# A change to a kernel

A Trainium2 kernel in raw Bass. Each change is traced through the code before it is run; then its result is given, and at the end why.

## The inputs

From the reference program:

~~~python
D_MODEL = 1024
BATCH = 1
SEQ = 256
DEPTH = 1
MEM_LEN = 256
EPS = 1e-6
S5_WIDTH = 512
S5_GROUP = 16
S5_GROUPS = S5_WIDTH // S5_GROUP
S5_STATE = 64
SGU_WIDTH = 1024
SGU_HEADS = 8
SGU_HEAD_DIM = SGU_WIDTH // SGU_HEADS
CHUNK = 128
XATTN_HEADS = 4
XATTN_HEAD_DIM = D_MODEL // XATTN_HEADS
D_FF = ((8 * D_MODEL // 3 + 255) // 256) * 256
OFF_U = S5_WIDTH
OFF_V = OFF_U + SGU_WIDTH
OFF_GA = OFF_V + SGU_WIDTH
OFF_GB = OFF_GA + D_MODEL
IN_COLS = OFF_GB + D_MODEL
DEPTH_2 = 2
GRID_W = 64
CTX_LEN = 256
HEAD_DIM = 64
BRANCH_WIDTH = D_MODEL // 2
FOURIER_GROUP_DIM = 64
FOURIER_GROUPS = BRANCH_WIDTH // FOURIER_GROUP_DIM
CONV_WIDTH = BRANCH_WIDTH
CONV_KERNEL = 31
GQA_Q_HEADS = BRANCH_WIDTH // HEAD_DIM
GQA_GROUP = 4
GQA_KV_HEADS = GQA_Q_HEADS // GQA_GROUP
DIFF_QK_DIM = HEAD_DIM
DIFF_V_DIM = 2 * HEAD_DIM
DIFF_HEADS = BRANCH_WIDTH // DIFF_V_DIM
N_BRANCH = 4
FFN_HIDDEN = -(-8 * D_MODEL // (3 * 256)) * 256
ROPE_BASE = 10000.0
Q_BLOCK = 128
LN_EPS = 1e-5
def setup_inputs(seed=0):
    out = dict(first_inputs(seed))
    for name, value in second_inputs(seed + 1).items():
        if name != "x":
            out[name + "_2"] = value
    return out
def setup_inputs(seed=0):
    import zlib
    import numpy as np
    out = dict(_drawn_inputs(seed))
    spreads = {}
    factors = {'mix_norm_g': 4.762,
     's5_lam_re': 8.0,
     's5_lam_im': 3.506,
     's5_log_step': 3.547,
     's5_b_re': 4.925,
     's5_b_im': 4.935,
     's5_c_re': 4.946,
     's5_c_im': 4.872,
     'sgu_ln_g': 8.0,
     'sgu_ln_b': 8.0,
     'sgu_bias': 7.574,
     'xattn_norm_g': 8.0,
     'mem_norm_g': 8.0,
     'ffn_norm_g': 3.892,
     'norm_mix_2': 8.0,
     'conv_b_2': 8.0,
     'conv_ln_g_2': 8.0,
     'conv_ln_b_2': 8.0,
     'q_norm_2': 8.0,
     'k_norm_2': 8.0,
     'lam_q1_2': 4.222,
     'lam_k1_2': 3.076,
     'lam_q2_2': 3.802,
     'lam_k2_2': 5.47,
     'diff_norm_2': 8.0,
     'norm_ffn_2': 6.851,
     'final_norm_2': 2.904}
    for name, (base, spread) in spreads.items():
        noise = np.random.default_rng([zlib.crc32(name.encode()), seed]).standard_normal(out[name].shape)
        drawn = base * np.exp(spread * noise) if base else spread * noise
        out[name] = __import__('jax').numpy.asarray(drawn.astype(out[name].dtype))
    for name, factor in factors.items():
        out[name] = (out[name] * factor).astype(out[name].dtype)
    return out
~~~

## The kernel

This version passes the check below. Parts that the changes do not touch are left out, as marked.

~~~python
from contextlib import ExitStack
import concourse.bass as bass
from concourse import mybir
import numpy as np
F32 = mybir.dt.float32
F32R = mybir.dt.float32r
ALU = mybir.AluOpType
ACT = mybir.ActivationFunctionType
AX = mybir.AxisListType
P = 128
T = 256
D = 1024
# ... lines 13 to 29 left out
UNIT = 2048
RAW = 4
REST = 2
# ... lines 33 to 36 left out
    at = 0
# ... lines 38 to 44 left out
NVEC = _place_columns()
FFN_BEHIND = {"c0": ("", "c0"), "x1": ("x1",)}
def schedule():
    s = [("glu", 1), ("gate_a", 4), ("proj_a", 2), ("gate_b", 4), ("proj_b", 4),
         ("out", 4), ("mem_q", 4), ("mem_o", 4)]
    def feed_forward(pre):
        return [(pre + "ffn_up", 22), (pre + "ffn_down", 11)]
    for p in ("c0", "x0", "c1", "x1"):
        if p == "c1":
            s += [(p + "kv", 1), (p + "dk", 2)] + feed_forward("x0") + [(p + "dv", 2)]
        else:
            s += [(p + k, n) for k, n in (
                ("conv_u", 2), ("conv_g", 2), ("four", 2), ("q", 2), ("kv", 1), ("dq", 2), ("dk", 2), ("dv", 2),
                ("gate0", 4), ("proj0", 2), ("gate1", 4), ("proj1", 2), ("gate3", 4), ("proj3", 2),
                ("gate2", 4), ("proj2", 2), ("out", 4))]
        for pre in FFN_BEHIND.get(p, ()):
            s += feed_forward(pre)
    return s
ROW_KIND = ("proj_a", "ffn_down")
BANKS = {"proj0": ((0, 1), (2, 3)), "gate1": ((0,), (1,), (2,), (0,)), "proj1": ((1, 2), (0, 1)),
         "gate3": ((2,), (0,), (1,), (2,)), "proj3": ((0, 1), (2, 0)), "gate2": ((1,), (2,), (0,), (1,)),
         "proj2": ((2, 3), (0, 1))}
BRANCHES = ("0", "1", "3", "2")
def row_kind(name):
    return name in ROW_KIND or name[2:] in ROW_KIND
FIRST, COUNT, BANK_USES, BANK_AFTER, UNIT_USES = {}, {}, {}, {}, {}
def _number_units():
    at, uses = 0, [0] * 4
    for name, n in schedule():
        FIRST[name], COUNT[name], BANK_USES[name] = at, n, list(uses)
        at += n
        if name[2:] in BANKS:
            for k, banks in enumerate(BANKS[name[2:]]):
                UNIT_USES[name, k] = [(b, uses[b]) for b in banks]
                uses = [x + (b in banks) for b, x in enumerate(uses)]
        elif row_kind(name):
            uses = [x + 1 for x in uses]
        elif name == "glu":
            uses = [uses[0] + 1, uses[1] + 1, uses[2], uses[3]]
        else:
            uses = [x + (n - b + 3) // 4 for b, x in enumerate(uses)]
        BANK_AFTER[name] = list(uses)
    return at
UNITS = _number_units()
def early_order():
    fill = [("zu", 0), ("zu", 1)] + [(name, k) for name in ("mem_k", "mem_v", "zv") for k in range(4)] + [("zu", 2), ("zu", 3)]
    start = [("ada", 0), ("ada", 1), ("xa", 0), ("xa", 1), ("ada", 2), ("ada", 3)]
    scan, a = [], 4
    for b, n in enumerate((4, 3, 3, 4, 3, 3, 4, 4)):
        ada = [("ada", a + i) for i in range(n)]
        scan.append((fill[2 * b:2 * b + 1] + ada[:n - 2] + (fill[2 * b + 1:2 * b + 2] if b < 7 else []), ada[n - 2:]))
        a += n
    return start, scan, fill[-1:]
EARLY_START, EARLY_SCAN, EARLY_END = early_order()
EARLY = EARLY_START + [x for parts in EARLY_SCAN for part in parts for x in part] + EARLY_END
EARLY_AT = {x: i for i, x in enumerate(EARLY)}
DENSE_AT = {x: i for i, x in enumerate([x for x in EARLY if x[0] != "ada"])}
def early_slot(i):
    return (i + 4 - len(EARLY) % 4) % 4
EARLY_LANDED = [sum(early_slot(i) == slot for i in range(len(EARLY))) for slot in range(4)]
MID = range(32, 40)
FILL_ADA = range(40, 48)
MID_BEFORE = {("gate_a", 2): (0,), ("proj_a", 1): (1,), ("gate_b", 1): (2,), ("gate_b", 3): (3,), ("proj_b", 2): (4,),
# ... lines 108 to 113 stand in the diff
    def plus(self, k):
        return Unit(self.first + k, self.turn)
    def count(self, k=0):
        return self.first + 4 * self.turn + k
    def quarter(self):
        return self.first // 4 + 1 + EARLY_LANDED[self.first % 4] + self.turn
def build(nc, t, out, consts):
    ctx = ExitStack()
    with ctx:
        def sb(name, shape, dt=F32):
            return ctx.enter_context(nc.sbuf_tensor(name, shape, dt))
        def sem(name):
            return ctx.enter_context(nc.semaphore(name))
        raw = sb("raw", [P, RAW, UNIT])
        over = ExitStack()
        with over:
            s5h = over.enter_context(nc.sbuf_tensor("s5h", [P, 8192], F32))
        w_high = sb("w_high", [P, RAW, UNIT], F32R)
        over = ExitStack()
        with over:
            s5z = over.enter_context(nc.sbuf_tensor("s5z", [P, 4096], F32))
        w_rest = sb("w_rest", [P, REST, UNIT], F32R)
        ahead_of_n = sb("ahead_of_n", [P, 48])
        over = ExitStack()
        with over:
            n_mem = over.enter_context(nc.sbuf_tensor("n_mem", [P, DC, T], F32))
            n_x = over.enter_context(nc.sbuf_tensor("n_x", [P, DC, T], F32))
        n_high = sb("n_high", [P, DC, T], F32R)
        n_rest = sb("n_rest", [P, DC, T], F32R)
        behind_n = sb("behind_n", [P, 208])
        over = ExitStack()
        with over:
            hx = over.enter_context(nc.sbuf_tensor("hx", [P, DC, T], F32))
            hc = over.enter_context(nc.sbuf_tensor("hc", [P, DC, T], F32))
# ... lines 148 to 153 stand in the diff
        kv_r = sb("kv_r", [P, 5632], F32R)
        ident = sb("ident", [P, P])
        dft64 = sb("dft64", [P, 2 * P])
        rope = sb("rope", [P, 2, T])
        over = ExitStack()
        with over:
            ada_rows = over.enter_context(nc.sbuf_tensor("ada_rows", [P, LAYERS, P], F32))
        qd_r = sb("qd_r", [P, T], F32R)
        b_ada = sb("b_ada", [P, LAYERS, 48])
        swap = sb("swap", [P, P])
        dup = sb("dup", [P, 2, P])
        pair_ones = sb("pair_ones", [P, P])
        ones = sb("ones", [P, P])
        masks = sb("masks", [P, 4])
        cols = sb("cols", [P, NVEC])
        cols2 = sb("cols2", [P, 6])
        tapc = sb("tapc", [P, LAYERS, TAPS * HC])
        mod = sb("mod", [P, LAYERS, 96])
        modg = sb("modg", [P, LAYERS, 2, 2, DC])
        silu_c = sb("silu_c", [P, DC, 2])
        flat = sb("flat", [P, 3])
        lam = sb("lam", [P, LAYERS, 8])
        stats = sb("stats", [P, 2, 8])
        soft = sb("soft", [P, 4, 4])
        q_scale = behind_n[:, 0:16].rearrange("p (a h) -> p a h", a=2)
        rstd = sb("rstd", [P, T])
        m = sb("m", [P, DC, T])
        gate = sb("gate", [P, DC, T])
        rope_sign = behind_n[:, 16:17]
        halves = [m[:, 0:HC, :], m[:, HC:DC, :]]
        over = ExitStack()
        with over:
            hid_high = over.enter_context(nc.sbuf_tensor("hid_high", [P, FC, T], F32R))
            hid_rest = over.enter_context(nc.sbuf_tensor("hid_rest", [P, FC, T], F32R))
        over = ExitStack()
        with over:
            b_high = over.enter_context(nc.sbuf_tensor("b_high", [P, HC, T], F32R))
            again = ExitStack()
            with again:
                b_sq = again.enter_context(nc.sbuf_tensor("b_sq", [P, HC, T], F32))
            b_rest = over.enter_context(nc.sbuf_tensor("b_rest", [P, HC, T], F32R))
            again = ExitStack()
            with again:
                work = again.enter_context(nc.sbuf_tensor("work", [P, 9216], F32))
            work_r = over.enter_context(nc.sbuf_tensor("work_r", [P, 9216], F32R))
        over = ExitStack()
        with over:
            b_land = over.enter_context(nc.sbuf_tensor("b_land", [P, 2048], F32))
        over = ExitStack()
        with over:
            s5w = over.enter_context(nc.sbuf_tensor("s5w", [P, 11264], F32))
        dft256 = work[:, 0:1024].rearrange("p (s l k) -> p s l k", s=2, l=2)
        conv_in = work[:, 1024:1024 + HC * (T + 2 * PAD)].rearrange("p (c t) -> p c t", c=HC)
        acc = work[:, 2176:3200].rearrange("p (c t) -> p c t", c=HC)
        qk = work[:, 3200:4480].rearrange("p (c t) -> p c t", c=HC + 1)
        dq = work[:, 4480:5504].rearrange("p (c t) -> p c t", c=HC)
        t1 = work[:, 5504:6784].rearrange("p (c t) -> p c t", c=HC + 1)
        t2 = work[:, 6784:8064].rearrange("p (c t) -> p c t", c=HC + 1)
        oT = work[:, 8064:9088].rearrange("p (c t) -> p c t", c=HC)
        og = work[:, 0:1024].rearrange("p (c t) -> p c t", c=HC)
        zu = work[:, 0:2048].rearrange("p (c t) -> p c t", c=DC)
        zv = work[:, 2048:4096].rearrange("p (a n) -> p a n", a=2)
        o_mem = work[:, 2048:4096].rearrange("p (c t) -> p c t", c=DC)
        out_high, out_rest = (work_r[:, i:i + 2048].rearrange("p (c t) -> p c t", c=DC) for i in (0, 2048))
# ... lines 218 to 250 left out
        tab_c = [s5a(0).rearrange(q4, r=4), s5a(2).rearrange(q4, r=4)]
        tab_s = [s5a(1).rearrange(q4, r=4), s5a(3).rearrange(q4, r=4)]
        yb_high, yb_rest = hid_high[:, 0:DC, :], work_r[:, 2048:4096].rearrange("p (c t) -> p c t", c=DC)
        zset = [(m[:, 0:4, :], gate[:, 0:4, :], s5a(4).rearrange(q4, r=4), s5a(5).rearrange(q4, r=4)),
                [s5z[:, 1024 * i:1024 * (i + 1)].rearrange(q4, r=4) for i in range(4)]]
        z_re, z_im = m[:, 4:8, :], gate[:, 4:8, :]
        BT = s5w[:, 0:2048].rearrange("p (i n k) -> p i n k", i=2, n=8)
        CT = s5w[:, 6144:8192].rearrange("p (i n k) -> p i n k", i=2, n=8)
        powers = s5h[:, 6144:8192].rearrange("p (i h n k) -> p i h n k", i=2, h=2, n=TILES)
        lo_c, hi_c, lo_s, hi_s = (powers[:, i, h] for i in range(2) for h in range(2))
        s5c = kv[:, 5120:5280].rearrange("p (i n) -> p i n", i=5)
        doubled = kv[:, 4096:4608].rearrange("p (i k h n) -> p i k h n", i=2, k=4, h=2)
        squared = kv[:, 4608:4672].rearrange("p (i n) -> p i n", i=2)
        xaT, xaR, yT = hc[:, 0:4, :], hc[:, 4:8, :], hc[:, 4:8, :]
        bblk = s5z[:, 0:2048].rearrange("p (i n g c) -> p i n g c", i=2, n=TILES, g=2)
        braw = s5z[:, 2048:3072].rearrange("p (i n c) -> p i n c", i=2, n=TILES)
        bbar = s5z[:, 3072:4096].rearrange("p (i n c) -> p i n c", i=2, n=TILES)
        btmp = work[:, 8192:8704].rearrange("p (n c) -> p n c", n=TILES)
        craw = work[:, 4096:5120].rearrange("p (i n k) -> p i n k", i=2, n=8)
        cblk = work[:, 6144:8192].rearrange("p (i n g k) -> p i n g k", i=2, n=8, g=2)
        rows = s5h[0:TILES, 4096:4096 + 16 * P].rearrange("p (i k) -> p i k", i=16)
        L = ctx.enter_context(nc.psum_tensor("L", [P, 4, 512], F32))
        M = ctx.enter_context(nc.psum_tensor("M", [P, 4, 512], F32))
        score_bank = (M[:, 0, :], M[:, 1, :])
        turned_bank = (M[:, 2, :], L[:, 3, :])
        head_bank = M[:, 3, :]
        landed = [sem(f"landed{i}") for i in range(RAW)]
        high_ready, rest_ready, unit_done = sem("high_ready"), sem("rest_ready"), sem("unit_done")
        early_done, early_out = sem("early_done"), sem("early_out")
        ident_in, x_in, mem_in, ctx_in, masks_in, rows_in, braw_in, craw_in = [
            sem(x) for x in ("ident_in", "x_in", "mem_in", "ctx_in", "masks_in", "rows_in", "braw_in", "craw_in")]
        params_turned, params_out, tokens_turned, blocks_turned, blocks_out, mod_turned, sgu_turned, sgu_w_out = [
            sem(x) for x in ("params_turned", "params_out", "tokens_turned", "blocks_turned", "blocks_out", "mod_turned",
                             "sgu_turned", "sgu_w_out")]
        s5_pow, n_again_high, n_again = sem("s5_pow"), sem("n_again_high"), sem("n_again")
        x_out, s5_cblk, s5_add, ln_centred = sem("x_out"), sem("s5_cblk"), sem("s5_add"), sem("ln_centred")
        mid_in = [sem(f"mid_in{i}") for i in range(2)]
        fill_in = [sem(f"fill_in{i}") for i in range(2)]
        mid_done, fill_done, late_rows_in = sem("mid_done"), sem("fill_done"), sem("late_rows_in")
        bank_free = [sem(f"bank_free{i}") for i in range(4)]
        consts_in, params_in = sem("consts_in"), sem("params_in")
        sgu_in, dft_in, lam_in = sem("sgu_in"), sem("dft_in"), sem("lam_in")
        flats_set, dve_step, act_step, pool_step = sem("flats_set"), sem("dve_step"), sem("act_step"), sem("pool_step")
        turned, turned_out = sem("turned"), sem("turned_out")
        sq_ready, sum_ready, ms_ready, root_ready, scaled, n_high_ready, n_ready = [
            sem(x) for x in ("sq_ready", "sum_ready", "ms_ready", "root_ready", "scaled", "n_high_ready", "n_ready")]
        ada_row, ada_rows_in, mod_ready = sem("ada_row"), sem("ada_rows_in"), sem("mod_ready")
        silu_ready = sem("silu_ready")
        s5_act_in, s5_act, s5_coef_rows, s5_coef, s5_blk, s5_tab = [
            sem(x) for x in ("s5_act_in", "s5_act", "s5_coef_rows", "s5_coef", "s5_blk", "s5_tab")]
        s5_bt, s5_bu, s5_rot, s5_scan, s5_w, s5_y, s5_yout, xa_ready = [
            sem(x) for x in ("s5_bt", "s5_bu", "s5_rot", "s5_scan", "s5_w", "s5_y", "s5_yout", "xa_ready")]
        gelu_y, branch_ready, glu_sig, merged = [
            sem(x) for x in ("gelu_y", "branch_ready", "glu_sig", "merged")]
        ln_sum, ln_sq, ln_root, ln_ready, sgu_mm, sgu_out, m_split = [
            sem(x) for x in ("ln_sum", "ln_sq", "ln_root", "ln_ready", "sgu_mm", "sgu_out", "m_split")]
        h_ready, q_ready, k_ready, v_ready, scores, neg_max, expd, probs, probs_T, probs_T_high, attended, o_ready = [
            sem(x) for x in ("h_ready", "q_ready", "k_ready", "v_ready", "scores", "neg_max", "expd", "probs",
                             "probs_T", "probs_T_high", "attended", "o_ready")]
        probs_T_rest, op_high, op_rest = sem("probs_T_rest"), sem("op_high"), sem("op_rest")
        up_act, hid_ready = sem("up_act"), sem("hid_ready")
        z_ready, four1, four1c, four2 = sem("z_ready"), sem("four1"), sem("four1c"), sem("four2")
        conv_a, conv_sig, conv_step, conv_st, conv_stc, conv_root, conv_n = [
            sem(x) for x in ("conv_a", "conv_sig", "conv_step", "conv_st", "conv_stc", "conv_root", "conv_n")]
# ... lines 315 to 320 stand in the diff
        on_sq, on_sum, on_ms, on_root = sem("on_sq"), sem("on_sum"), sem("on_ms"), sem("on_root")
        lam_dot, lam_exp = sem("lam_dot"), sem("lam_exp")
        stored, spilled, restored = sem("stored"), sem("spilled"), sem("restored")
        block = ctx.enter_context(nc.Block())
        def col(name, c, n=1):
            return cols[:, COLS[name] + c:COLS[name] + c + n]
        def each_unit(eng, name, body, start=0):
            first, n = FIRST[name] + start, COUNT[name] - start
            turns = 0 if name.endswith("ffn_down") else n // 4
            if turns > 1:
                with eng.Fori(0, turns) as i:
                    for k in range(4):
                        body(Unit(first + k, i), start + 4 * i + k, k)
            else:
                turns = 0
            for k in range(4 * turns, n):
                body(Unit(first + k), start + k, start + k)
        def uses(name, k, turn=0):
            return BANK_USES[name][k % 4] + k // 4 + turn
        def split_high(act, u):
            act.wait_ge(landed[u.first % 4], 16 * u.quarter())
            if u.first >= 4:
                act.wait_ge(unit_done, u.count(-3))
            else:
                act.wait_ge(s5_y, 8)
# ... lines 346 to 353 stand in the diff
            if u.first + 3 < last:
                split_high(act, u.plus(3))
        def ahead_rest(dve, u, last):
            if u.first + 1 < last:
                split_rest(dve, u.plus(1))
        PASSES = (("c0", 0, 1), ("x0", 0, 0), ("c1", 1, 1), ("x1", 1, 0))
        NORM_H = {0: 1, 1: 2, 3: 4, 5: 6, 7: 8}
        RESTORED = {4: 16, 8: 32}
        NORM_OF = {"c0": 3, "x0": 7, "c1": 8, "x1": 11}
        FFN_NORM = {"": 4, "c0": 5, "x0": 9, "x1": 12}
        BEFORE_NORM = {2: "out", 6: "ffn_down", 9: "x0out", 11: "x0ffn_down", 12: "x1out", 13: "x1ffn_down"}
        OPEN_NORMS = (2, 12)
        NORMS_BEHIND = {"mem": (3,), "c0gqa": (4, 5, 6, 7), "x0gqa": (8, 9), "x1gqa": (12,)}
        NEXT_NORM = {"": 5, "c0": 7, "x0": 10}
        LAST_ALONE = OPEN_NORMS + (11,)
        OUT_NORM = {"c0": 4, "x0": 8}
        FULL_OF = {"c0": 0, "x0": 1, "x1": 2}
        ROPE_OF = {"x0": 0, "x1": 1}
        HID_OF = {"": 0, "c0": 1, "x0": 2, "x1": 3}
        NUM_OF = {p[0]: i for i, p in enumerate(PASSES)}
        DVE_CHUNKS = HC
        CONV_STEPS = HC + DVE_CHUNKS * (TAPS - 1)
        SCALED = [DC * k for k in range(14)]
        NREADY = {k: DC * i for i, k in enumerate((2, 3, 4, 5, 7, 8, 9, 10, 11, 12))}
        NHIGH, NHIGH_EVENTS = {}, {}
        count = 0
        for x in ("yb", "merged", 2, "o_mem", 3, "c0", 4, 5, 7, "x0", 8, 9, 10, 11, "x1", 12):
            if isinstance(x, int):
                NHIGH[x] = count
                count += DC
            else:
                NHIGH_EVENTS[x] = count
                count += 4
        y1 = work[:, 5504:7552].rearrange("p (c a k) -> p c a k", c=HC, a=2)
        def after(name, b):
            return BANK_AFTER[name][b]
        def evacuated(eng, name):
            for b in range(4):
                eng.wait_ge(bank_free[b], after(name, b))
        def multiplied(eng, name):
            eng.wait_ge(unit_done, FIRST[name] + COUNT[name])
        FILL = {"mem": (), "diff": (("gate1", 0, 4), ("proj1", 0, 1)),
                "gqa": (("proj1", 1, 2), ("gate3", 0, 4), ("proj3", 0, 2), ("gate2", 0, 2))}
        AHEAD = {"mem": 0, "diff": 0, "gqa": 4}
        def fill_units(key):
            return [(key[:2] + name, k) for name, k0, k1 in FILL[kind_of(key)] for k in range(k0, k1)]
        def quarters_at(key, i):
            units, ahead, n = fill_units(key), AHEAD[kind_of(key)], len(TASKS[key])
            spread = 4 * len(units) - ahead
            at = range(ahead) if i < 0 else range(ahead + spread * i // n, ahead + spread * (i + 1) // n)
            return [units[x // 4] + (x % 4,) for x in at]
        def ended_at(key, i):
            return [(name, k) for name, k, q in quarters_at(key, i) if q == 3]
        TASKS = {}
        def _tasks():
            g = group = head = 0
            for key, heads, maps in [("mem", MEM_HEADS, 1)] + [(p + k, h, n) for p in ("c0", "x0", "x1")
                                                              for k, h, n in (("diff", DIFF_HEADS, 2), ("gqa", 8, 1))]:
                tasks = []
                for h in range(heads):
                    for qt in range(2):
                        for mp in range(maps):
                            tasks.append(dict(g=g, group=group, head=head, h=h, qt=qt, map=mp,
                                              whole=mp == maps - 1, end=mp == maps - 1 and qt == 1))
# ... lines 418 to 487 left out
                    eng.dma_start(ada_rows[at:at + 4, l, :], flat_rope[32 * q + s:32 * q + s + 1, :]).then_inc(landed_, 16)
        def s5_tile(b):
            return 4 * (b % 4) + (16 if b < 4 else 0)
        @block.sync
        def _(sp):
            sp.dma_start(ident[:, :], consts["ident"]).then_inc(ident_in, 16)
            sp.dma_start(x_rows, t["x"][0].rearrange("(a p) n -> p a n", p=P)).then_inc(x_in, 16)
            sp.dma_start(masks[:, :], consts["masks"]).then_inc(masks_in, 16)
            sp.dma_start(par[0:2, P:2 * P], t["diff_norm_2"]).then_inc(params_in, 16)
            for k, name in enumerate(("q_norm_2", "k_norm_2")):
                for h in range(2):
                    sp.dma_start(par[2 + 2 * k:4 + 2 * k, P + h * HEAD:P + (h + 1) * HEAD], t[name]).then_inc(params_in, 16)
            for l in range(LAYERS):
                sp.dma_start(par[0:TAPS * HC, (2 + l) * P:(3 + l) * P],
                             t["conv_w_2"][l].rearrange("k (c n) -> (k c) n", n=P)).then_inc(params_in, 16)
                sp.dma_start(par[0:48, 1024 + l * P:1024 + (l + 1) * P],
                             t["b_ada_2"][l].rearrange("(r k) -> r k", k=P)).then_inc(params_in, 16)
            sp.dma_start(gate[:, :, :].rearrange("p a t -> p (a t)").rearrange("p (a n) -> p a n", a=2),
                         t["mem"][0].rearrange("(a p) n -> p a n", p=P)).then_inc(mem_in, 16)
            w_in = t["w_in"][0]
            early_from = {"xa": (w_in, 0), "zu": (w_in, HALF), "zv": (w_in, HALF + D),
                          "mem_k": (t["w_k"][0], 0), "mem_v": (t["w_v"][0], 0)}
            def load_early(i):
                name, k = EARLY[i]
                slot = early_slot(i)
                if i >= 4:
                    sp.wait_ge(early_done, i - 3)
                if name == "ada":
                    l, g, kc = k // 24, k // 8 % 3, k % 8
                    sp.dma_start(raw[:, slot, :], t["w_ada_2"][l, kc * P:(kc + 1) * P, g * UNIT:(g + 1) * UNIT]).then_inc(landed[slot], 16)
                else:
                    w, at = early_from[name]
                    sp.dma_start(raw[:, slot, :].rearrange("p (k n) -> p k n", k=DC),
                                 w.rearrange("(k p) n -> p k n", p=P)[:, :, at + 256 * k:at + 256 * (k + 1)]).then_inc(landed[slot], 16)
            for i in range(4):
                load_early(i)
            for k, name in enumerate(("lam_q1_2", "lam_k1_2", "lam_q2_2", "lam_k2_2")):
                for l in range(LAYERS):
                    sp.dma_start(par[:, 512 + (4 * l + k) * HEAD:512 + (4 * l + k + 1) * HEAD],
                                 t[name][l:l + 1, :].partition_broadcast(P)).then_inc(lam_in, 16)
            for name, dst in (("dft64", dft64), ("swap", swap), ("pair_ones", pair_ones)):
                sp.dma_start(dst[:, :], consts[name]).then_inc(consts_in, 16)
            for i in range(4, len(EARLY)):
                load_early(i)
            def ada_rows_of(a):
                return t["w_ada_2"][a // 24, a % 8 * P:(a % 8 + 1) * P, a // 8 % 3 * UNIT:(a // 8 % 3 + 1) * UNIT]
            def load_mid(i):
                if i == 0:
                    sp.wait_ge(s5_y, 8)
                elif i == 1:
                    sp.wait_ge(sgu_mm, 4)
                else:
                    sp.wait_ge(mid_done, i - 1)
                sp.dma_start(mid_slot[i % 2], ada_rows_of(MID[i])).then_inc(mid_in[i % 2], 16)
            def load_fill(i):
                if i < 2:
                    sp.wait_ge(merged, 8)
                else:
                    sp.wait_ge(fill_done, i - 1)
                sp.dma_start(fill_slot[i % 2], ada_rows_of(FILL_ADA[i])).then_inc(fill_in[i % 2], 16)
            def load(u, src, dst=None):
                slot = u.first % 4
                if u.first >= 4:
                    sp.wait_ge(rest_ready, u.count(-3))
# ... lines 552 to 557 stand in the diff
                    for i in FILL_BEHIND_LOAD.get(u.first, ()):
                        load_fill(i)
            def load_cols(name, w, at, step=256):
                wv = w.rearrange("(k p) n -> p k n", p=P)
                k = wv.shape[1]
                each_unit(sp, name, lambda u, j, _: load(
                    u, wv[:, :, bass.ds(at + step * j, step)],
                    raw[:, u.first % 4, :].rearrange("p (k n) -> p k n", k=k)))
            def load_rows(name, w):
                wv = w.rearrange("(k p) n -> p k n", p=P)
                each_unit(sp, name, lambda u, j, _: load(
                    u, wv[:, bass.ds(2 * j, 2), :], raw[:, u.first % 4, :].rearrange("p (k n) -> p k n", k=2)), start=0)
            def load_ffn(name, gate_w, up_w, down_w):
                gv, uv = (w.rearrange("(k p) n -> p k n", p=P) for w in (gate_w, up_w))
                def one(u, j, k):
                    half = (j - (k % 2)) * 128 if isinstance(j, int) else (u.turn * 512 + (k // 2) * 256)
                    load(u, (gv if k % 2 == 0 else uv)[:, :, bass.ds(half, 256)],
                         raw[:, u.first % 4, :].rearrange("p (k n) -> p k n", k=DC))
                each_unit(sp, name + "up", one)
                load_rows(name + "down", down_w)
            load(Unit(FIRST["glu"]), t["s5_w_glu"][0].rearrange("(k p) n -> p k n", p=P),
                 raw[:, FIRST["glu"] % 4, :].rearrange("p (k n) -> p k n", k=HC))
            load_cols("gate_a", w_in, HALF + 2 * D)
            load_rows("proj_a", t["w_proj_a"][0])
            load_cols("gate_b", w_in, HALF + 3 * D)
            load_cols("proj_b", t["w_proj_b"][0], 0)
            load_cols("out", t["w_out"][0], 0)
            load_cols("mem_q", t["w_q"][0], 0)
            load_cols("mem_o", t["w_xo"][0], 0)
            def load_ffns(*behind):
                for pre in behind:
                    l = 1 if pre == "x1" else 0
                    load_ffn(pre + "ffn_", *((t["w_gate"][0], t["w_up"][0], t["w_down"][0]) if pre == "" else
                                             (t["w_ffn1_2"][l], t["w_ffn3_2"][l], t["w_ffn2_2"][l])))
            for p, l in (("c0", 0), ("x0", 0), ("c1", 1), ("x1", 1)):
                w = t["w_in_2"][l]
                if p != "c1":
                    load_cols(p + "conv_u", w, 512)
                    load_cols(p + "conv_g", w, 1024)
                    load_cols(p + "four", w, 0)
                    load_cols(p + "q", w, 1536)
                load_cols(p + "kv", w, 2048)
                if p != "c1":
                    load_cols(p + "dq", w, 2304)
                load_cols(p + "dk", w, 2816)
                if p == "c1":
                    load_ffns("x0")
                load_cols(p + "dv", w, 3328)
                if p == "c1":
                    continue
                other = (hx if p == "c0" else hc)[:, :, :].rearrange("p a t -> p (a t)")
                if p != "x1":
                    sp.wait_ge(h_ready, 5 if p == "c0" else 9)
                    sp.dma_start(spill, other).then_inc(spilled, 16)
                for b in BRANCHES:
                    load_cols(p + f"gate{b}", w, 3840 + int(b) * D)
                    load_cols(p + f"proj{b}", t[("w_four_2", "w_conv_2", "w_gqa_2", "w_diff_2")[int(b)]][l], 0, 512)
                load_cols(p + "out", t["w_out_2"][l], 0)
                if p != "x1":
                    sp.wait_ge(o_ready, NHEADS[p + "gqa"])
                    sp.wait_ge(spilled, 16 * (FULL_OF[p] + 1))
                    sp.dma_start(other, spill).then_inc(restored, 16)
                load_ffns(*FFN_BEHIND.get(p, ()))
        @block.gpsimd
        def _(pool):
# ... lines 623 to 651 left out
            def make_table(b):
# ... lines 653 to 670 left out
                pool.sem_inc(s5_tab, 1)
# ... lines 672 to 727 left out
        def _(pe):
            mm = nc.tensor.matmul
            def begin(u, banks):
                pe.wait_ge(rest_ready, u.count(1))
# ... lines 732 to 734 left out
            def parts(u, shape):
                return [w[:, u.first % n, :].rearrange("p (k n) -> p k n", k=shape)
                        for w, n in ((w_high, RAW), (w_rest, REST))]
# ... lines 738 to 743 left out
            def first_unit(u, k, name, chunk, xh, xr):
# ... lines 745 to 751 left out
                ins.then_inc(unit_done, 1)
# ... lines 753 to 756 left out
            def cols_unit(u, k, name, xh, xr, kc=DC):
# ... lines 758 to 763 left out
                ins.then_inc(unit_done, 1)
            def quarter_unit(name, k, q):
                u = Unit(FIRST[name] + k)
# ... lines 767 to 776 left out
                else:
                    wh, wr = parts(u, DC)
                    o, c0 = q // 2, q % 2 * 4
                    for c in range(c0, c0 + 4):
                        ins = product(L[:, banks[0], o * T:(o + 1) * T], wh[:, c, o * P:(o + 1) * P], wr[:, c, o * P:(o + 1) * P],
                                      n_high[:, c, :], n_rest[:, c, :], c == 0, c == DC - 1)
                if q == 3:
                    ins.then_inc(unit_done, 1)
# ... lines 785 to 790 left out
            def cols_linear(name, before={}, chunk=None, start=0, xh=n_high, xr=n_rest):
                def one(u, j, k):
                    if isinstance(j, int) and j in before:
                        before[j]()
                    if chunk is not None and u.first == FIRST[name]:
# ... lines 796 to 799 left out
            def rows_linear(name, before={}):
                def one(u, j, k):
# ... lines 802 to 810 left out
                    ins.then_inc(unit_done, 1)
                each_unit(pe, name, one)
            def acc_unit(u, xh, xr, at, first, last, halfway=None):
                wh, wr = parts(u, 2)
                for c in range(2):
                    for o in range(DC):
                        if halfway is not None and c == 0 and o == DC // 2:
# ... lines 818 to 822 left out
                ins.then_inc(unit_done, 1)
            def acc_linear(name, xh, xr, before={}):
                first, n = FIRST[name], COUNT[name]
# ... lines 826 to 870 left out
            def attention(key, before, parts_of, values_of, beside={}, clear={}, between=None, ahead=None):
# ... lines 872 to 919 left out
                if ahead is not None:
# ... lines 921 to 926 left out
                for i, x in enumerate(tasks):
# ... lines 928 to 933 left out
                    if between is not None:
# ... lines 935 to 953 left out
            def early_cols(x, acts, chunk=None):
                w, bank = early_begin(x)
                if chunk is None:
# ... lines 957 to 1098 left out
            u = Unit(FIRST[name])
# ... lines 1100 to 1105 left out
            ins.then_inc(unit_done, 1)
# ... lines 1107 to 1155 left out
            def feed_forward(pre):
# ... lines 1157 to 1162 left out
                if pre == "c0":
# ... lines 1164 to 1167 left out
            for num, (p, l, s) in enumerate(PASSES):
# ... lines 1169 to 1172 left out
                def fourier_heads():
                    evacuated(pe, p + "four")
                    pe.wait_ge(root_ready, NORM_OF[p] + 1)
                    if p == "c0":
# ... lines 1177 to 1213 left out
                if full:
                    cols_linear(p + "conv_u", chunk=first_chunk)
                    if p == "c0":
# ... lines 1217 to 1227 left out
                else:
                    cols_linear(p + "kv", chunk=first_chunk)
                    cols_linear(p + "dk", before={0: lambda: (turn_v(), square_sums()), 1: lambda: norm(9)})
                    feed_forward("x0")
# ... lines 1232 to 1279 left out
        def _(act):
            A = nc.scalar.activation
            def linear(name, one, beside={}, start=0, until={}):
                def step(u, j, k):
# ... lines 1284 to 1286 left out
                    if one is not None:
                        act.wait_ge(unit_done, u.count(1))
                        ins = one(j, k, u)
                        if ins is not None:
# ... lines 1291 to 1317 left out
            def highs_of(k, shift, c0=0, c1=DC):
                if k not in (2, 4):
                    act.wait_ge(mod_ready, 2 if k in (8, 10, 11, 12) else 1)
                for c in range(c0, c1):
# ... lines 1322 to 1334 left out
            def gate_out(name, k):
                nf, at = FULL_OF[name[:2]], BRANCHES.index(name[-1])
                act.wait_ge(merged, 8 + 16 * nf + (4 * (at - 1) + k + 1 if at else 0))
                act.wait_ge(unit_done, FIRST[name] + k + 1)
# ... lines 1339 to 1341 left out
            def unit_ended(name, k, more=True):
                if name[2:6] == "gate":
                    gate_out(name, k)
                if more:
                    ahead_high(act, Unit(FIRST[name] + k + 1), UNITS)
            def attention(key, beside={}, ahead=None):
# ... lines 1348 to 1350 left out
                def split(at, only=None):
                    for what, h, x, _ in SPLITS[key, at]:
                        if only is not None and h != only:
# ... lines 1354 to 1376 left out
                if ahead is None:
# ... lines 1378 to 1381 left out
                if kind_of(key) == "diff":
                    ahead_high(act, Unit(FIRST[fill_units(key)[0][0]]), UNITS)
# ... lines 1384 to 1442 left out
            def ada_out(grp, src):
# ... lines 1444 to 1451 left out
                act.sem_inc(ada_row, 1)
# ... lines 1453 to 1565 left out
            def feed_forward(pre):
# ... lines 1567 to 1581 left out
                first, n = FIRST[pre + "ffn_up"], COUNT[pre + "ffn_up"]
                def step(u, j, k2):
                    ahead_high(act, u, UNITS)
                    if k2 % 2 == 0:
                        act.wait_ge(unit_done, u.count(1))
# ... lines 1587 to 1589 left out
                with act.Fori(0, n // 4 - 1) as i:
                    for k2 in range(4):
                        ahead_high(act, Unit(first + 4 + k2, i), UNITS)
                        if k2 % 2 == 0:
                            act.wait_ge(unit_done, Unit(first + 4 + k2, i).count(1))
# ... lines 1595 to 1600 left out
                if k is None:
                    linear(pre + "ffn_down", None)
                else:
                    beside = {4: lambda: squares_of(k, hx if pre == "c0" else hc), 6: lambda: root_of(k),
                              7: lambda: highs_of(k, shift_of[k], 0, 4), 8: lambda: highs_of(k, shift_of[k], 4, DC)}
                    if pre == "c0":
                        beside[0], beside[2] = lambda: squares_of(6, hx), lambda: root_of(6)
                    linear(pre + "ffn_down", None, beside)
                    if pre == "x0":
                        squares_of(11, hx)
            for num, (p, l, s) in enumerate(PASSES):
# ... lines 1612 to 1621 left out
                if p == "c0":
                    act.wait_ge(late_rows_in, 16 * 8 * 3)
                    act.dma_start(rope[:, :, :], consts["rope"].rearrange("p (a t) -> p a t", a=2)).then_inc(consts_in, 16)
                if full:
                    if p == "c0":
# ... lines 1627 to 1670 left out
                if not full:
                    feed_forward("x0")
# ... lines 1673 to 1710 left out
                if rx is not None:
# ... lines 1712 to 1726 left out
                if p in OUT_NORM:
                    def squares_behind_merge(k):
                        act.wait_ge(m_split, 4 * (3 + nf) + 4)
                        squares_of(k, hx if p == "c0" else hc)
# ... lines 1731 to 1745 left out
        def _(dve):
# ... lines 1747 to 1752 left out
            def linear(name, one=None, beside={}, start=0, until={}):
                def step(u, j, k):
# ... lines 1755 to 1757 left out
                    if one is not None:
                        dve.wait_ge(unit_done, u.count(1))
# ... lines 1760 to 1766 left out
            def scale_chunk(h, gain, c, dst=None, root=None):
                V.scalar_tensor_tensor((m if dst is None else dst)[:, c, :], h[:, c, :], gain(c), rstd[:, :] if root is None else root,
                                       ALU.mult, ALU.mult).then_inc(scaled, 1)
            def scale_chunks(h, gain, c0=0, c1=DC, dst=None, root=None):
                for c in range(c0, c1):
# ... lines 1772 to 1776 left out
            def rest_chunks(k, shift, c0=0, c1=DC):
                for c in range(c0, c1):
# ... lines 1779 to 1791 left out
            def turn_out(h, base):
# ... lines 1793 to 1798 left out
                dve.sem_inc(h_ready, 1)
            def n_split(src, count, scale=None, b0=0, b1=4, to_high=n_high, to_rest=n_rest):
                for b in range(b0, b1):
                    dve.wait_ge(n_high_ready, count + b + 1)
                    rest, x, high = to_rest[:, 2 * b:2 * b + 2, :], src[:, 2 * b:2 * b + 2, :], to_high[:, 2 * b:2 * b + 2, :].bitcast(F32)
                    if scale is None:
# ... lines 1805 to 1807 left out
            def merge_unit(name, k):
                i = name[-1]
                at, owner = BRANCHES.index(i), name[:2] + "gate" + i
                dve.wait_ge(unit_done, FIRST[name] + k + 1)
                for x, (bank, used) in enumerate(UNIT_USES[name, k]):
# ... lines 1813 to 1823 left out
                    else:
                        dve.sem_inc(merged, 1)
            def unit_ended(name, k, more=True):
                if name[2:6] == "proj":
                    merge_unit(name, k)
                if more:
                    ahead_rest(dve, Unit(FIRST[name] + k + 1), UNITS)
            def add_to_h(name, h, gain, beside={}, until={}):
# ... lines 1832 to 1838 left out
                dve.sem_inc(h_ready, 1)
            def merge_rows(name, first, beside={}):
                linear(name, beside=beside)
                dve.wait_ge(unit_done, FIRST[name] + COUNT[name])
                def pair(x, b):
                    return x[:, 2 * b:2 * b + 2, :].rearrange("p a t -> p (a t)")
                for b in range(5):
                    if b < 4:
                        V.tensor_tensor(pair(m if first else gate, b), pair(gate, b), L[:, b, :], ALU.mult).then_inc(bank_free[b], 1)
                    if b:
                        dve.wait_ge(bank_free[b - 1], after(name, b - 1))
                        if first:
                            dve.sem_inc(merged, 1)
                        else:
                            V.tensor_tensor(pair(m, b - 1), pair(m, b - 1), pair(gate, b - 1), ALU.add).then_inc(merged, 1)
            def attention(key, out_of, negl=None, beside={}, ahead=None):
# ... lines 1855 to 1866 left out
                def normalise(i, x):
# ... lines 1868 to 1871 left out
                    if negl is None:
# ... lines 1873 to 1887 left out
                if ahead is None:
# ... lines 1889 to 1892 left out
                for i, x in enumerate(tasks):
# ... lines 1894 to 1905 left out
                    if i == 0 and kind_of(key) == "diff":
                        ahead_rest(dve, Unit(FIRST[fill_units(key)[0][0]]), UNITS)
# ... lines 1908 to 2014 left out
            dve.sem_inc(s5_pow, 1)
# ... lines 2016 to 2107 left out
            def modulation_out(l, bank):
# ... lines 2109 to 2115 left out
                dve.sem_inc(mod_ready, 1)
            dve.sem_inc(h_ready, 1)
            dve.sem_inc(h_ready, 1)
# ... lines 2119 to 2134 left out
            def turned_context(b):
                dve.wait_ge(turned, b + 1)
                V.tensor_copy(hc[:, 2 * b:2 * b + 2, :].rearrange("p a t -> p (a t)"), L[:, b % 2, :]).then_inc(ctx_out, 1)
                if b == 3:
                    dve.wait_ge(ctx_out, 4)
                    dve.sem_inc(h_ready, 1)
# ... lines 2141 to 2164 left out
            def feed_forward(pre):
                h = hc if pre == "c0" else hx
# ... lines 2167 to 2173 left out
                first, cnt = FIRST[pre + "ffn_up"], COUNT[pre + "ffn_up"]
                base = FC // 2 * HID_OF[pre]
                steps = n[0]
                def pair(i, k2, gates, done):
# ... lines 2178 to 2187 left out
                    dve.sem_inc(bank_free[k2 - 1], 1)
                    dve.sem_inc(bank_free[k2], 1)
# ... lines 2190 to 2192 left out
                def turn(i):
                    for k2 in range(4):
                        u = Unit(first + k2, i)
                        ahead_rest(dve, u, UNITS)
                        if k2 % 2:
                            if pre == "x0":
                                dve.wait_ge(kd_in, 64 * 3)
                            dve.wait_ge(unit_done, u.count(1))
# ... lines 2201 to 2205 left out
                for k2 in range(cnt - 4 * turns):
                    u = Unit(first + 4 * turns + k2)
                    ahead_rest(dve, u, UNITS)
                    if k2 % 2:
                        dve.wait_ge(unit_done, u.count(1))
# ... lines 2211 to 2214 left out
                if next_ is None:
                    linear(name)
                else:
                    if pre == "":
                        g_, s_, src = ffn_gain("c0"), ffn_shift("c0"), hc
                    else:
                        p_, src = ("x0", hx) if pre == "c0" else ("c1", hc)
                        g_, s_ = mix_gain(*PASSES[NUM_OF[p_]][1:]), mix_shift(*PASSES[NUM_OF[p_]][1:])
                    def last_chunks():
                        scale_chunks(hx, last_gain, 3, DC, hx)
                        dve.wait_ge(scaled, SCALED[6] + DC)
                        dve.sem_inc(h_ready, 1)
# ... lines 2227 to 2229 left out
                    if pre == "c0":
# ... lines 2231 to 2233 left out
                dve.wait_ge(unit_done, FIRST[name] + COUNT[name])
# ... lines 2235 to 2240 left out
                dve.sem_inc(h_ready, 1)
            for num, (p, l, s) in enumerate(PASSES):
# ... lines 2243 to 2260 left out
                if not full:
                    linear(p + "kv")
                    linear(p + "dk", beside={1: lambda: (inverse_root(9), scale_chunks(hx, ffn_gain("x0")))},
                           until={0: lambda: (v_out(), mean_squares(), k_normed())})
                    rest_chunks(9, ffn_shift("x0"))
                    feed_forward("x0")
# ... lines 2267 to 2277 left out
                def taps_done():
                    dve.wait_ge(conv_step, CONV_STEPS * (nf + 1))
                    dve.sem_inc(conv_st, 1)
# ... lines 2281 to 2303 left out
                def conv_centre():
# ... lines 2305 to 2307 left out
                    dve.sem_inc(conv_n, 1)
# ... lines 2309 to 2311 left out
                def conv_scale():
# ... lines 2313 to 2316 left out
                    dve.sem_inc(conv_n, 1)
# ... lines 2318 to 2322 left out
                linear(p + "conv_u", beside={1: lambda: modulation_out(1, 1)} if p == "c0" else {})
# ... lines 2324 to 2334 left out
                linear(p + "dq", beside={0: lambda: (taps(12, 4), q_scales(), rotate_q() if rx is not None else signed_sines()), 1: lambda: taps(16, 2)})
# ... lines 2336 to 2340 left out
                if rx is not None:
# ... lines 2342 to 2358 left out
                def heads_normed():
                    head_normed(2)
                    dve.sem_inc(q_ready, 1)
# ... lines 2362 to 2380 left out
                if p in OUT_NORM:
                    k = OUT_NORM[p]
                    src, g_, s_ = (hx, ffn_gain(""), zero) if p == "c0" else (hc, mix_gain(1, 1), mix_shift(1, 1))
# ... lines 2384 to 2426 left out
def kernel(**inputs):
# ... lines 2428 to 2431 left out
    for name in _INS:
        a = np.ascontiguousarray(inputs[name])
        arrays[f"in_{name}"] = a
        t[name] = nc.dram_tensor(f"in_{name}", a.shape, mybir.dt.from_np(a.dtype), kind="ExternalInput").ap()
    for name, a in shape_constants().items():
        arrays[f"const_{name}"] = a
        consts[name] = nc.dram_tensor(f"const_{name}", a.shape, mybir.dt.from_np(a.dtype), kind="ExternalInput").ap()
    out = nc.dram_tensor("out_0", (1, T, D), F32, kind="ExternalOutput").ap()
# ... lines 2440 to 2442 left out
~~~

## The check

Each version is built for the chip and then run in the instruction-level simulator with its race detector on. The run must end, and the outputs must be finite and agree with the reference within bounds. A version can fail by a data race, a semaphore race, a deadlock, NaN or inf, wrong values, a read of memory that it has not written, or a refusal by the build. The simulator fills memory that was never written with NaN and refuses most reads of bytes that still belong to an earlier tile. The race detector takes semaphore waits and drains, with what follows from them, as order. Queue order serves between TensorE's matmuls and transposes, except in the row-tile case below; on another engine it does not order a compute instruction's write after an earlier compute instruction's read, whatever the distance. It also counts as data races, when nothing orders them, two engines on one PSUM bank and 32-partition quadrant, reads included; two matmuls from different row tiles of one tiling mode into one bank and quadrant; and two Pool instructions in which different Q7 cores both read or both write the same 16 partitions, the cores being counted from each operand's start partition. A wait on an engine's compute instruction covers its earlier compute instructions. Most reads of SBUF or PSUM bytes last written under another tensor's name are refused, padding included.

## Change 1, to the kernel above

~~~diff
--- before.py
+++ after.py
@@ -108,6 +108,10 @@
               ("out", 1): (5,), ("norm", 2): (6, 7)}
 MID_BEHIND_LOAD = {3: (0,), 6: (1,), 8: (2,), 11: (3,), 13: (4,), 15: (5,), 18: (6,), 21: (7,)}
 FILL_BEHIND_LOAD = {20: (0, 1), 26: (2, 3, 4, 5, 6, 7)}
+KEPT = 15
+def kept_at(p, unit):
+    at = unit - FIRST[p + "gate1"] - 1
+    return at if 0 <= at < KEPT else None
 class Unit:
     def __init__(self, first, turn=0):
         self.first, self.turn = first, turn
@@ -148,6 +152,7 @@
         hx_r = sb("hx_r", [P, DC, T], F32R)
         hc_r = sb("hc_r", [P, DC, T], F32R)
         spill = nc.dram_tensor("spill", (P, DC * T), F32).ap()
+        kept_rest = [nc.dram_tensor(f"kept_rest{i}", (P, UNIT), F32).ap() for i in range(KEPT)]
         over = ExitStack()
         with over:
             kv = over.enter_context(nc.sbuf_tensor("kv", [P, 5632], F32))
@@ -315,6 +320,7 @@
         qk_sq, qk_sum, qk_ms, qk_root, qk_n, d_rot, kd_in = [
             sem(x) for x in ("qk_sq", "qk_sum", "qk_ms", "qk_root", "qk_n", "d_rot",
                              "kd_in")]
+        rest_out, rest_in = sem("rest_out"), [sem(f"rest_in{i}") for i in range(REST)]
         qn_sum, qn_root = sem("qn_sum"), sem("qn_root")
         sq_added, ctx_out = sem("sq_added"), sem("ctx_out")
         half_in = [sem(f"half_in_{x}") for x in ("q", "dq", "dk", "k")]
@@ -346,8 +352,16 @@
             nc.scalar.activation(w_high[:, u.first % 4, :], raw[:, u.first % 4, :], ACT.Copy).then_inc(high_ready, 1)
         def split_rest(dve, u):
             dve.wait_ge(high_ready, u.count(1))
+            at = kept_at("x0", u.first)
+            if at is not None:
+                dve.wait_ge(rest_in[u.first % REST], 16 * (at // REST + 1))
+                dve.sem_inc(rest_ready, 1)
+                return
             if u.first >= 2:
                 dve.wait_ge(unit_done, u.count(-1))
+            out_at = kept_at("c0", u.first - REST)
+            if out_at is not None:
+                dve.wait_ge(rest_out, 16 * (out_at + 1))
             nc.vector.tensor_tensor(w_rest[:, u.first % 2, :], raw[:, u.first % 4, :],
                                     w_high[:, u.first % 4, :].bitcast(F32), ALU.subtract).then_inc(rest_ready, 1)
         def ahead_high(act, u, last):
@@ -552,6 +566,14 @@
                 else:
                     sp.wait_ge(early_done, len(EARLY) - 3 + u.first)
                 sp.dma_start(raw[:, slot, :] if dst is None else dst, src).then_inc(landed[slot], 16)
+                stored_ = kept_at("c0", u.first - 4)
+                if stored_ is not None:
+                    sp.dma_start(kept_rest[stored_], w_rest[:, u.first % REST, :].bitcast(F32)).then_inc(rest_out, 16)
+                again = kept_at("x0", u.first - 3)
+                if again is not None:
+                    sp.wait_ge(rest_out, 16 * KEPT)
+                    sp.wait_ge(unit_done, u.count(-4))
+                    sp.dma_start(w_rest[:, (u.first - 3) % REST, :].bitcast(F32), kept_rest[again]).then_inc(rest_in[(u.first - 3) % REST], 16)
                 if isinstance(u.turn, int) and u.turn == 0:
                     for i in MID_BEHIND_LOAD.get(u.first, ()):
                         load_mid(i)
~~~

### Trace

1. The hunks in order.
   - Hunk 1 adds `KEPT = 15` and `kept_at`, an index from a unit number.
   - Hunk 2 adds fifteen DRAM tensors `kept_rest{i}` of (128, 2048) F32.
   - Hunk 3 adds one semaphore `rest_out` and two semaphores `rest_in{0,1}`.
   - Hunk 4 changes `split_rest` on the vector engine. For kept x0 units it waits on `rest_in` and raises `rest_ready` without a subtract. For the unit two past a kept c0 unit it waits on `rest_out`.
   - Hunk 5 adds to `load` on the sync queue a store of `w_rest` to DRAM and a reload from DRAM into `w_rest`.

2. Unit numbers from `schedule()`.
   - The units before c0 take 0 to 26.
   - In c0, `c0gate0` is 42-45, `c0proj0` 46-47, `c0gate1` 48-51, `c0proj1` 52-53, `c0gate3` 54-57, `c0proj3` 58-59, `c0gate2` 60-63, `c0proj2` 64-65 and `c0out` 66-69.
   - The two feed-forwards take 70-135. Then x0 starts at 136, with `x0gate0` 151-154, `x0gate1` 157-160, `x0gate2` 169-172 and `x0out` 175-178.
   - Kept units are therefore 49..63 in c0 and 158..172 in x0, a constant offset of 109.

3. Are the kept weights the same in both passes? The load loop has `("c0", 0, 1), ("x0", 0, 0)` as name and layer, so both read `t["w_in_2"][0]` and layer 0 of the projections, in the same `BRANCHES` order. Unit 49 and unit 158 are both gate1 k=1, and 63 and 172 are both gate2 k=3. The high part is still split from `raw`, so the stored remainder fits it.

4. Could a `Fori` body match by its static `u.first`? The looped units are the `ffn_up` ones, with first units 70-73 and 103-106 and later ones from 182 on. 70-4=66 and 70-2=68 are past 63, and none lies in 161..175. The kept stretches have at most four units per name, so `turns > 1` is false and they unroll.

5. Does the store read finished bytes? In `load(u)` the queue first waits `rest_ready >= u.count(-3)`, that is u.first-3. With n = u.first-4 this is n+1, the split of unit n. For n=49 it is `load(53)`, `rest_ready >= 50`, slot 53%2 = 1, equal to 49%2. The source is complete.

6. Is the store finished before its slot is rewritten? The next writer of unit n's slot is `split_rest(n+2)`, with `out_at = kept_at("c0", u.first - REST)` and `rest_out >= 16*(out_at+1)`. By intent that covers the store. For n=63 the writer is unit 65 with 240. Whether the value 16*(at+1) can only come from stores 0..at must be tested separately.

7. Which stores can be in flight together?
   - Store 0 (unit 49) is issued in `load(53)` after `rest_ready >= 50`. Nothing on the sync queue waits for its completion afterwards.
   - `load(54)` waits `rest_ready >= 51`, which is the split of unit 50, then issues store 1.
   - The split of unit 50 looks at `kept_at("c0", 48)`, which is None, so it has no `rest_out` wait.
   - The split of unit 51 waits `rest_out >= 16`, and by program order comes after the split of unit 50.
   - So store 1 may be issued before store 0 has landed and before the wait for 16 has passed. Both add to the same semaphore.

8. Does a middle trip close this? For unit n, store n+1 needs the split of n+1, and that split waits only for store n-1. Store n is held by no one until the split of n+2. Thus two stores may overlap throughout, for example at=6 and at=7 (units 55 and 56): `split_rest` of unit 57 waits 16*7 = 112, while the increments of store 7 may already be arriving. Only the last wait, 240 of 240, is exact.

9. Does the common sync queue order them? The Trainium skill, on the page "DMA: Bandwidth & Descriptors", says a DMA's engines each post their own increment, completion is not FIFO per issuing engine, and two DMAs in flight on one semaphore can let a wait for 16·(k+1) pass before DMA k has fully landed. It asks for one semaphore per in-flight slot. The rows are 128 partitions, so sixteen engines take part. Fast engines can supply increments from store 1 while a slow one still owes one for store 0. Then the subtract of unit 51 writes `w_rest[:, 1, :]` while store 0 is still reading it. The `rest_in` list is split by parity, while `rest_out` is not.

10. Is `rest_in` exact? Unit 158 (at 0, slot 0) and 159 (at 1, slot 1) each wait 16; unit 160 waits 32 on slot 0; unit 172 (at 14) waits 128. The reload of unit n+2 in `load(n+5)` waits `unit_done >= u.count(-4)`, which is n+1, so unit n is done. Unit n began after `rest_ready` n+1, raised after the `rest_in` wait. One DMA per semaphore is in flight, so it closes.

11. Can the reload overwrite a live slot? For unit 158, `load(161)` waits `unit_done >= 157`, so unit 156, the last reader of slot 0, has ended. `rest_out >= 240` covers the DRAM contents in full.

12. Can the bare `dve.sem_inc(rest_ready, 1)` overtake the subtract of unit 157? The reload sits in `load(161)` behind `rest_ready >= 158`, which is that subtract, and the increment for 158 follows `rest_in0 >= 16`. The chain holds. For 159 onwards the earlier increments are sequencer ones too.

13. Is there a cycle? `split_rest(n+2)` needs the store in `load(n+4)`, which needs only `rest_ready` n+1; the last one is in `load(67)`, inside `c0out`, before `sp.wait_ge(o_ready, ...)`. The reload of unit n needs `unit_done` n-1, the same threshold the subtract had used; the last is in `load(175)`, before the x0 `o_ready` wait. No cycle shows.

14. Operand forms: both DMAs use `.bitcast(F32)` on the SBUF side against F32 DRAM, so no casting on the sync queue. The bytes stay under the name `w_rest`. Builder rules for an F32R operand last written by a DMA are not printed.

15. Weighing: data, indices, slots and deadlock close. The open fault is `rest_out`, one counter for stores that overlap, with waits at intermediate values that different increments can meet. It is met first at the split of unit 51. The overwrite of `w_rest` by the subtract is its consequence, so a semaphore race is forecast ahead of a data race. A pass remains possible if the queue's stores are treated as landing in order.

Verdict before the run: it fails with a semaphore race (chance of passing: 24 in 100).

### Result

The version failed with a semaphore race.

~~~text
SemaphoreRace: DVE (I-20458) waits for semaphore $225 rest_out >= 16, which can be met by SP (I-314) (incremented it to 16) and also by SP (I-317) (incremented it to 32): on hardware the wait may pass after either.
~~~

## Trying a fix

Steps 7 to 9 found this fault: the DVE wait rest_out >= 16 is the split of unit 51, and SP's increments to 16 and 32 are stores 0 and 1, both possibly in flight. Each slot needs its own count; the reload's wait must name both.

~~~diff
--- before.py
+++ after.py
@@ -321,5 +321,5 @@
             sem(x) for x in ("qk_sq", "qk_sum", "qk_ms", "qk_root", "qk_n", "d_rot",
                              "kd_in")]
-        rest_out, rest_in = sem("rest_out"), [sem(f"rest_in{i}") for i in range(REST)]
+        rest_out, rest_in = [[sem(f"{x}{i}") for i in range(REST)] for x in ("rest_out", "rest_in")]
         qn_sum, qn_root = sem("qn_sum"), sem("qn_root")
         sq_added, ctx_out = sem("sq_added"), sem("ctx_out")
@@ -362,5 +362,5 @@
             out_at = kept_at("c0", u.first - REST)
             if out_at is not None:
-                dve.wait_ge(rest_out, 16 * (out_at + 1))
+                dve.wait_ge(rest_out[out_at % REST], 16 * (out_at // REST + 1))
             nc.vector.tensor_tensor(w_rest[:, u.first % 2, :], raw[:, u.first % 4, :],
                                     w_high[:, u.first % 4, :].bitcast(F32), ALU.subtract).then_inc(rest_ready, 1)
@@ -569,8 +569,9 @@
                 stored_ = kept_at("c0", u.first - 4)
                 if stored_ is not None:
-                    sp.dma_start(kept_rest[stored_], w_rest[:, u.first % REST, :].bitcast(F32)).then_inc(rest_out, 16)
+                    sp.dma_start(kept_rest[stored_], w_rest[:, u.first % REST, :].bitcast(F32)).then_inc(rest_out[stored_ % REST], 16)
                 again = kept_at("x0", u.first - 3)
                 if again is not None:
-                    sp.wait_ge(rest_out, 16 * KEPT)
+                    for i in range(REST):
+                        sp.wait_ge(rest_out[i], 16 * ((KEPT - i + REST - 1) // REST))
                     sp.wait_ge(unit_done, u.count(-4))
                     sp.dma_start(w_rest[:, (u.first - 3) % REST, :].bitcast(F32), kept_rest[again]).then_inc(rest_in[(u.first - 3) % REST], 16)
~~~

Store n+2 follows the split of unit n+2, which follows the wait for store n, so each semaphore has one store in flight. The totals are 8 and 7 stores, 128 and 112, as the reload asks. One more semaphore is taken. The remaining risk is the bare increment of rest_ready: unlike the subtract's, it covers no vector work still running, and a left-out wait may have leaned on that. A pass is more likely. Chance of passing: 75 in 100.

The patched version passed the check.

The run confirms that the last try's patch clears the semaphore race, and that no second fault shows in this check; it was not run on a chip. The forecast's doubt about the bare `rest_ready` increment, which turned on left-out waits, did not come true here. The patch cures the fault: neighbouring stores may still overlap and the whole change stays, at the price of one more semaphore.

## Why change 1 failed

The deciding rule when DMAs share one completion semaphore and an engine waits for at least a count is that an uncounted DMA's increment is safe only if it is ordered after the wait or after the increments that the wait counted. Store 1 is ordered after neither. Before the change no printed DMA read `w_rest`, and `dve.wait_ge(unit_done, u.count(-1))` held the subtract behind the slot's last matmuls. On a chip, unit 51's subtract could overwrite bytes that store 0 is still reading, leaving a wrong remainder for x0.

The trace in hindsight. The forecast was right, and by the right cause. Steps 7 and 8 decided it, with step 9 supplying the rule.

Step 7 is false in one sentence: "Nothing on the sync queue waits for its completion afterwards". `load(161)` does `sp.wait_ge(rest_out, 16 * KEPT)`, 240, which step 11 itself uses. What holds is that no such wait stands between store 0 and store 1. The conclusion is unaffected.

Step 3 misquotes the load loop. The triples that it gives stand in `PASSES`; the load loop has `("c0", 0), ("x0", 0)`. The layer is 0 for both passes either way, so its conclusion holds.

The pass of the patched version answers, for this check, the questions of steps 10 to 14 on `rest_in`, the live slot, the bare `sem_inc`, the cycle and the bitcast DMAs. No step rested on left-out lines for the finding.

To carry over. When DMAs share one completion semaphore and an engine waits for an intermediate multiple of 16, check that each later DMA on that semaphore is ordered after that wait, or after the completion of the DMAs that the wait counts; a reuse distance of two slots can leave two stores in flight.
